# A change to a kernel

A Trainium2 kernel in Tile. Each change is traced through the code before it is run; then its result is given, and at the end why.

## The inputs

From the reference program:

~~~python
D_MODEL = 1024
BATCH = 1
SEQ = 256
DEPTH = 4
N_MIXERS = 3
MOBA_HEADS = 8
MOBA_HEAD_DIM = D_MODEL // MOBA_HEADS
MOBA_BLOCK = 256
MOBA_TOPK = 3
MOBA_Q_BLOCK = 64
SCONV_WIDTH = 3
GDN_HEADS = 8
GDN_HEAD_DIM = D_MODEL // GDN_HEADS
GDN_CONV_WIDTH = 4
GDN_CHUNK = 64
FFN_DIM = 2816
FFN_CONV_WIDTH = 3
NORM_EPS = 1e-6
NEG_INF = -1e30
N_MOBA = (DEPTH + 2) // 3
N_SCONV = (DEPTH + 1) // 3
N_GDN = DEPTH // 3
kernel_name = 'hybrid_moba_shortconv_gdn_convffn'
_drawn_inputs = setup_inputs
def setup_inputs(seed: int = 0) -> dict:
    key = jax.random.key(seed)
    ks = jax.random.split(key, 24)
    f32 = jnp.float32
    d = D_MODEL
    def dense(k, shape):
        return jax.random.normal(k, shape, f32) * (shape[-2] ** -0.5)
    def gain(k, shape):
        return 1.0 + 0.02 * jax.random.normal(k, shape, f32)
    def conv(k, shape):
        return jax.random.normal(k, shape, f32) * (shape[-2] ** -0.5)
    dt = jnp.exp(jax.random.uniform(ks[14], (N_GDN, GDN_HEADS), f32, math.log(1e-3), math.log(1e-1)))
    return {
        'x': jax.random.normal(ks[0], (BATCH, SEQ, d), f32),
        'mix_norm': gain(ks[1], (DEPTH, d)),
        'ffn_norm': gain(ks[2], (DEPTH, d)),
        'final_norm': gain(ks[3], (d,)),
        'moba_w_qkv': dense(ks[4], (N_MOBA, d, 3 * d)),
        'moba_w_o': dense(ks[5], (N_MOBA, d, d)),
        'sconv_w_in': dense(ks[6], (N_SCONV, d, 3 * d)),
        'sconv_conv': conv(ks[7], (N_SCONV, SCONV_WIDTH, d)),
        'sconv_w_out': dense(ks[8], (N_SCONV, d, d)),
        'gdn_w_in': dense(ks[9], (N_GDN, d, 4 * d + 2 * GDN_HEADS)),
        'gdn_conv': conv(ks[10], (N_GDN, GDN_CONV_WIDTH, 3 * d)),
        'gdn_a_log': jnp.log(jax.random.uniform(ks[11], (N_GDN, GDN_HEADS), f32, 1.0, 16.0)),
        'gdn_dt_bias': dt + jnp.log(-jnp.expm1(-dt)),
        'gdn_norm': gain(ks[12], (N_GDN, GDN_HEAD_DIM)),
        'gdn_w_o': dense(ks[13], (N_GDN, d, d)),
        'ffn_w_up': dense(ks[15], (DEPTH, d, 2 * FFN_DIM)),
        'ffn_conv': conv(ks[16], (DEPTH, FFN_CONV_WIDTH, 2 * FFN_DIM)),
        'ffn_w_down': dense(ks[17], (DEPTH, FFN_DIM, d)),
    }
def setup_inputs(seed=0):
    import zlib
    import numpy as np
    out = dict(_drawn_inputs(seed))
    spreads = {}
    factors = {}
    for name, (base, spread) in spreads.items():
        noise = np.random.default_rng([zlib.crc32(name.encode()), seed]).standard_normal(out[name].shape)
        drawn = base * np.exp(spread * noise) if base else spread * noise
        out[name] = jnp.asarray(drawn.astype(out[name].dtype))
    for name, factor in factors.items():
        out[name] = (out[name] * factor).astype(out[name].dtype)
    return out
~~~

## The kernel

This version passes the check below.

~~~python
from contextlib import ExitStack
import numpy as np
import concourse.bass as bass
import concourse.tile as tile
from concourse import mybir
from concourse._compat import with_exitstack
F32 = mybir.dt.float32
F32R = mybir.dt.float32r
AF = mybir.ActivationFunctionType
ALU = mybir.AluOpType
PSUM = bass.MemoryType.PSUM
P = 128
D = 1024
T = 256
DEPTH = 4
KB = D // P
H = 8
FFN = 2816
FB = FFN // P
EPS = 1e-6
CH = 8
CW = CH * P
N_MOBA, N_SCONV, N_GDN = 2, 1, 1
G_H = 4
BLK = 16
NB = 10
GDN_FILL = "q0 q1 q2 q3 q4 q5 q6 q7 v0 v1 v2 v3 z0 z1 z2 z3"
TILE = 0.327
LAG = 2.0
LQ, LI1, LI2, LV, LO = 6.0, 7.0, 10.0, 6.0, 6.0
PV_MIX = 0
PV_FFN = PV_MIX + DEPTH * KB
PV_FIN = PV_FFN + DEPTH * KB
PV_SC = PV_FIN + KB
PV_GC = PV_SC + 3 * KB
PV_FC = PV_GC + 4 * 3 * KB
PV_GN = PV_FC + DEPTH * 3 * 2 * FB
PV_N = PV_GN + 1
C_ID = 0
C_ONE = C_ID + P
C_BASE = C_ONE + P
C_TRI = C_BASE + 3 * P
C_NEG = C_TRI + P
C_BD = C_NEG + P
C_LV = C_BD + P
C_ST = C_LV + P
C_N = C_ST + 2 * H
def constants():
    i = np.arange(P)
    c = np.zeros((P, C_N), np.float32)
    c[:, C_ID:C_ID + P] = np.eye(P)
    c[:, C_ONE:C_ONE + P] = 1.0
    dist0 = i[:, None] - i[None, :]
    dist1 = P + i[:, None] - np.arange(2 * P)[None, :]
    base = np.concatenate([dist0, dist1], 1).astype(np.float32)
    c[:, C_BASE:C_BASE + 3 * P] = np.where(base >= 0, base, 1e33)
    c[:, C_TRI:C_TRI + P] = i[:, None] <= i[None, :]
    c[:, C_NEG:C_NEG + P] = np.where(i[None, :] >= i[:, None], 0.0, -1e30)
    c[:, C_ST:C_ST + 2 * H] = i[:, None] % (2 * H) == np.arange(2 * H)[None, :]
    c[:, C_BD:C_BD + P] = i[:, None] // BLK == i[None, :] // BLK
    c[:, C_LV:C_LV + P] = (c[:, C_BD:C_BD + P] == 0) & (i[:, None] // BLK == i[None, :] // BLK + 1) \
        & (i[:, None] // BLK % 2 == 1)
    return c
class Stream:
    RAW, AHEAD, FINE = 4, 4, 2
    def __init__(self, nc, pool, dram, n):
        self.nc, self.pool, self.dram, self.n = nc, pool, dram, n
        self.raw, self.parts = {}, {}
        self.loaded = self.split = self.piece = 0
        self.at = 0
    def pieces(self, c):
        n = 2 if c < self.FINE else 1
        return [slice(i * CW // n, (i + 1) * CW // n) for i in range(n)]
    def load_piece(self):
        c = self.loaded
        if c < self.n:
            if self.piece == 0:
                self.raw[c] = self.pool.tile([P, CW], F32, name="wraw", bufs=self.RAW)
            s = self.pieces(c)[self.piece]
            self.nc.sync.dma_start(out=self.raw[c][:, s], in_=self.dram[c][:, s])
            self.piece += 1
            if self.piece == len(self.pieces(c)):
                self.loaded, self.piece = c + 1, 0
    def load(self):
        c = self.loaded
        while self.loaded == c and c < self.n:
            self.load_piece()
    def convert(self):
        c = self.split
        if c < self.n:
            while self.loaded <= c:
                self.load()
            raw = self.raw.pop(c)
            hi = self.pool.tile([P, CW], F32R, name="whi", bufs=self.AHEAD + 1)
            lo = self.pool.tile([P, CW], F32R, name="wlo", bufs=self.AHEAD + 1)
            for s in self.pieces(c):
                self.nc.scalar.copy(hi[:, s], raw[:, s])
                self.nc.vector.tensor_sub(lo[:, s], raw[:, s], hi[:, s].bitcast(F32))
            self.parts[c] = (hi, lo)
            self.split += 1
            self.load()
    def take(self, n=1):
        c, o = divmod(self.at, CH)
        if o == 0:
            self.parts.pop(c - 1, None)
            while self.split < min(self.n, c + self.AHEAD):
                self.convert()
        self.at += n
        hi, lo = self.parts[c]
        s = slice(o * P, (o + n) * P)
        return hi[:, s], lo[:, s]
class Weave:
    def __init__(self):
        self.t, self.done, self.steps = 0.0, {}, []
    def set(self, name, lag=0.0):
        self.done[name] = self.t + lag
    def add(self, step):
        self.steps.append([self.t, step])
    def due(self, at):
        return max((self.done.get(n, 1e9) for n in at), default=self.t) if isinstance(at, tuple) else at
    def pump(self):
        while True:
            step = next((s for s in self.steps if self.due(s[0]) <= self.t), None)
            if step is None:
                return
            try:
                cost, wait = next(step[1])
                self.t += cost
                step[0] = wait if isinstance(wait, tuple) else self.t + wait
            except StopIteration:
                self.steps.remove(step)
    def until(self, at):
        while self.due(at) > self.t:
            self.t = min([self.due(at)] + [self.due(s[0]) for s in self.steps])
            assert self.t < 1e9, (at, [s[0] for s in self.steps])
            self.pump()
    def run(self, fill):
        for f in fill:
            if isinstance(f, tuple):
                self.until(f)
            else:
                self.t += f
            self.pump()
        while self.steps:
            self.until(min(self.due(s[0]) for s in self.steps))
            self.pump()
@with_exitstack
def trunk(ctx: ExitStack, tc: tile.TileContext, xT, wstream, pvec, cst, wba, hv, out, stop=99):
    nc = tc.nc
    V, S, G = nc.vector, nc.scalar, nc.gpsimd
    keep = ctx.enter_context(tc.tile_pool(name="keep", bufs=1))
    wpool = ctx.enter_context(tc.tile_pool(name="wpool", bufs=1))
    psum = ctx.enter_context(tc.tile_pool(name="psum", bufs=1, space=PSUM))
    tmp = ctx.enter_context(tc.tile_pool(name="tmp", bufs=2))
    x = keep.tile([P, KB, T], F32, name="x")
    xht = keep.tile([P, KB, T], F32R, name="xh")
    xlt = keep.tile([P, KB, T], F32R, name="xl")
    xh, xl = [[z[:, k, :] for k in range(KB)] for z in (xht, xlt)]
    pv = keep.tile([P, PV_N], F32, name="pv")
    cs = keep.tile([P, C_N], F32, name="cs")
    half8 = keep.tile([P, 2, 8], F32, name="half8")
    V.memset(half8[:, 0], -0.5)
    V.memset(half8[:, 1], 0.5)
    warm = keep.tile([P, 8], F32, name="warm")
    S.activation(warm, half8[:, 0], AF.Square)
    ws = Stream(nc, wpool, wstream, wstream.shape[0])
    nc.sync.dma_start(out=pv[:, :PV_SC], in_=pvec[:, :PV_SC])
    for k in range(0, KB, 2):
        nc.sync.dma_start(out=x[:, k:k + 2], in_=xT[:, k:k + 2])
        ws.load_piece()
    nc.sync.dma_start(out=cs[:, :C_TRI], in_=cst[:, :C_TRI])
    ws.load()
    nc.sync.dma_start(out=pv[:, PV_SC:], in_=pvec[:, PV_SC:])
    ws.load()
    nc.sync.dma_start(out=cs[:, C_TRI:], in_=cst[:, C_TRI:])
    class Tensor:
        last = None
        def matmul(self, *a, **k):
            self.last = nc.tensor.matmul(*a, **k)
        def transpose(self, *a, **k):
            self.last = nc.tensor.transpose(*a, **k)
    PE = Tensor()
    def after(inst):
        tc.add_manual_dep(inst.ins, PE.last.ins.name, mybir.DependencyInfo(
            mybir.DependencyClass.NoSync, mybir.DependencyReason.SCHED_ONLY), reason="a DMA's latency")
    ident = cs[:, C_ID:C_ID + P]
    tri = cs[:, C_TRI:C_TRI + P]
    ones = cs[:, C_ONE:C_ONE + P]
    def bank(tag, bufs=4):
        return psum.tile([P, 512], F32, name=tag, bufs=bufs)
    def col(c):
        return pv[:, c:c + 1]
    sums = []
    def feed(n, gain, square=True):
        xn = x[:, n, :]
        if gain is not None:
            S.activation(xh[n], xn, AF.Copy, scale=col(gain + n))
            V.scalar_tensor_tensor(xl[n], xn, col(gain + n), xh[n].bitcast(F32),
                                   op0=ALU.mult, op1=ALU.subtract)
        if square:
            squares(n)
    def squares(n):
        if n == 0:
            sums.clear()
        sq = tmp.tile([P, T], F32, name="sq", bufs=5)
        S.activation(sq, x[:, n, :], AF.Square)
        if 0 < n < KB - 2:
            G.tensor_add(sums[0], sums[0], sq)
        else:
            sums.append(sq)
    wv = Weave()
    ctx.enter_context(tc.manual_schedule(engines={mybir.EngineType.PE}))
    class Norm:
        def steps(self):
            wv.done.pop("norm", None)
            if not sums:
                for n in range(KB):
                    squares(n)
            ps = bank("sm")
            for i, sq in enumerate(sums):
                for j in range(2):
                    PE.matmul(ps[:, j:j + 1], lhsT=sq[:, j * P:(j + 1) * P], rhs=ones[:, 0:1],
                              start=(i == 0 and j == 0), stop=(i == 2), skip_group_check=True)
            ms = tmp.tile([P, 2], F32, name="ms")
            V.tensor_scalar(ms, ps[:, 0:2], 1.0 / D, EPS, op0=ALU.mult, op1=ALU.add)
            self.rt = tmp.tile([P, 2], F32, name="rt")
            G.tensor_tensor(self.rt, ms, half8[:, 0, 0:2], op=ALU.pow)
            yield 0.3, 1.5 * LAG
            pb = bank("sm")
            for j in range(2):
                PE.matmul(pb[:, j * P:(j + 1) * P], lhsT=self.rt[:, j:j + 1].to_broadcast([P, P]), rhs=ident,
                          start=True, stop=True)
            self.rb = tmp.tile([P, T], F32, name="rb")
            S.copy(self.rb, pb[:, :T])
            self.rb2 = self.rb.unsqueeze(1).to_broadcast([P, 2, T])
            wv.set("norm")
            yield 0.45, 0
    def product(ps, n, rh, rl, ks=None):
        for k in range(n):
            wh, wl = ws.take()
            PE.matmul(ps, lhsT=wh, rhs=rh[k], start=(k == 0), stop=False, skip_group_check=True)
            PE.matmul(ps, lhsT=wh, rhs=rl[k], start=False, stop=False, skip_group_check=True)
            PE.matmul(ps, lhsT=wl, rhs=rh[k], start=False, stop=(k == n - 1), skip_group_check=True)
            yield TILE
    def product2(ps, ks, n, rh, rl):
        for k in ks:
            for g in range(2):
                wh, wl = ws.take()
                po = ps[:, g * T:(g + 1) * T]
                first, last = k == 0 and g == 0, k == n - 1
                PE.matmul(po, lhsT=wh, rhs=rh[k], start=first, stop=False, skip_group_check=True)
                PE.matmul(po, lhsT=wh, rhs=rl[k], start=False, stop=False, skip_group_check=True)
                PE.matmul(po, lhsT=wl, rhs=rh[k], start=False, stop=last, skip_group_check=True)
            yield 2 * TILE
    def pairs(z):
        return z.rearrange("p (g t) -> p g t", g=2)
    def residual(n_k, rh, rl, gain, parts=1, needs=None):
        pss = {}
        for i in range(parts):
            ks = range(i * n_k // parts, (i + 1) * n_k // parts)
            if needs:
                yield needs[i]
            for n in range(0, KB, 2):
                if i == 0:
                    pss[n] = bank("mm")
                yield from product2(pss[n], ks, n_k, rh, rl)
                if i == parts - 1:
                    xn = x[:, n:n + 2, :]
                    V.tensor_add(xn, xn, pairs(pss[n]))
                    feed(n, gain)
                    feed(n + 1, gain)
    def split(dst_h, dst_l, src):
        S.copy(dst_h, src)
        V.tensor_sub(dst_l, src, dst_h.bitcast(F32))
    def conv(y, u, taps):
        S.activation(y, u, AF.Copy, scale=col(taps[0]))
        for d, c in enumerate(taps[1:], 1):
            V.scalar_tensor_tensor(y[:, d:], u[:, :T - d], col(c), y[:, d:], op0=ALU.mult, op1=ALU.add)
    def ffn(l, gain):
        base = PV_FC + l * 3 * 2 * FB
        nm = Norm()
        with tc.tile_pool(name=f"ffn{l}", bufs=1) as pool:
            ah = pool.tile([P, FB, T], F32R, name="ah")
            al = pool.tile([P, FB, T], F32R, name="al")
            def gate(j, ps):
                yield 0, ("norm",)
                u = pool.tile([P, 2, T], F32, name="u", bufs=2)
                V.tensor_mul(u, pairs(ps), nm.rb2)
                y = pool.tile([P, 2, T], F32, name="y", bufs=2)
                for g in range(2):
                    conv(y[:, g, :], u[:, g, :],
                         [base + k * 2 * FB + g * FB + j for k in (2, 1, 0)])
                S.activation(y[:, 0, :], y[:, 0, :], AF.Silu)
                a = pool.tile([P, T], F32, name="a", bufs=2)
                V.tensor_mul(a, y[:, 0, :], y[:, 1, :])
                split(ah[:, j, :], al[:, j, :], a)
            def fill():
                for j in range(FB):
                    ps = bank("mm")
                    yield from product2(ps, range(KB), KB, xh, xl)
                    if j == 0:
                        wv.add(nm.steps())
                    wv.add(gate(j, ps))
                yield from residual(FB, [ah[:, j, :] for j in range(FB)], [al[:, j, :] for j in range(FB)], gain)
            wv.run(fill())
    def moba(gain):
        scale = P ** -0.5
        nm = Norm()
        with tc.tile_pool(name="moba", bufs=1) as pool:
            rq = pool.tile([P, 2, T], F32, name="rq")
            pT = pool.tile([P, H, 3, P], F32, name="pT")
            v = pool.tile([P, 2, D], F32, name="v")
            oh = pool.tile([P, H, T], F32R, name="oh")
            ol = pool.tile([P, H, T], F32R, name="ol")
            rows = (slice(0, P), slice(P, 3 * P))
            def head(h, ps):
                yield 0, ("norm",)
                if h == 0:
                    V.tensor_scalar(rq[:, 0, :], nm.rb, -scale, None, op0=ALU.mult)
                    V.tensor_copy(rq[:, 1, :], nm.rb)
                qk = pool.tile([P, 2, T], F32, name="qk", bufs=2)
                V.tensor_mul(qk, pairs(ps), rq)
                nb = pool.tile([P, 3 * P], F32, name="nb", bufs=2)
                S.mul(nb, cs[:, C_BASE:C_BASE + 3 * P], 2.0 ** -(h + 1))
                yield 0, LAG
                sc = bank("sm")
                PE.matmul(sc[:, :P], lhsT=qk[:, 0, :P], rhs=qk[:, 1, :P], start=True, stop=True)
                PE.matmul(sc[:, P:3 * P], lhsT=qk[:, 0, P:], rhs=qk[:, 1, :], start=True, stop=True)
                p = pool.tile([P, 3 * P], F32, name="p", bufs=2)
                st = pool.tile([P, 6], F32, name="st", bufs=2)
                for i, s in enumerate(rows):
                    V.tensor_tensor_reduce(out=p[:, s], in0=sc[:, s], in1=nb[:, s], scale=1.0, scalar=3e38,
                                           op0=ALU.add, op1=ALU.min, accum_out=st[:, i:i + 1])
                    S.activation(p[:, s], p[:, s], AF.Exp, bias=st[:, i:i + 1], scale=-1.0,
                                 accum_out=st[:, 2 + i:3 + i])
                V.reciprocal(st[:, 4:6], st[:, 2:4])
                for i, s in enumerate(rows):
                    V.tensor_scalar(p[:, s], p[:, s], st[:, 4 + i:5 + i], None, op0=ALU.mult)
                yield 0.65, 2.5 * LAG
                pt = bank("sm")
                for i in range(3):
                    PE.transpose(pt[:, i * P:(i + 1) * P], p[:, i * P:(i + 1) * P], ident)
                S.copy(pT[:, h].rearrange("p a b -> p (a b)"), pt[:, :3 * P])
                wv.set(f"p{h}", LAG)
                yield 0.16, 0
            def mix(half, pss):
                for t in range(2):
                    S.activation(v[:, t, half * 512:(half + 1) * 512], pss[t], AF.Copy, scale=nm.rt[:, t:t + 1])
                yield 0, LAG
                for h in range(4 * half, 4 * half + 4):
                    yield 0, (f"p{h}",)
                    po = bank("sm")
                    hs = slice(h * P, (h + 1) * P)
                    PE.matmul(po[:, :T], lhsT=v[:, 0, hs], rhs=pT[:, h, 0:2, :], start=True, stop=False)
                    PE.matmul(po[:, P:T], lhsT=v[:, 1, hs], rhs=pT[:, h, 2, :], start=False, stop=True)
                    split(oh[:, h, :], ol[:, h, :], po[:, :T])
                    yield 0.65, 0
                wv.set(f"o{half}", LAG)
            def fill():
                for n in list(wv.done):
                    if n != "norm":
                        wv.done.pop(n)
                for h in range(H):
                    ps = bank("mm")
                    yield from product2(ps, range(KB), KB, xh, xl)
                    if h == 0:
                        wv.add(nm.steps())
                    wv.add(head(h, ps))
                for half in range(2):
                    pss = [bank("mm") for _ in range(2)]
                    for k in range(KB):
                        wh, wl = ws.take(4)
                        for t in range(2):
                            th, tl = xh[k][:, t * P:(t + 1) * P], xl[k][:, t * P:(t + 1) * P]
                            PE.matmul(pss[t], lhsT=th, rhs=wh, start=(k == 0), stop=False)
                            PE.matmul(pss[t], lhsT=tl, rhs=wh, start=False, stop=False)
                            PE.matmul(pss[t], lhsT=th, rhs=wl, start=False, stop=(k == KB - 1))
                        yield 4 * TILE
                    wv.add(mix(half, pss))
                yield from residual(H, [oh[:, h, :] for h in range(H)], [ol[:, h, :] for h in range(H)], gain,
                                    parts=2, needs=[("o0",), ("o1",)])
            wv.run(fill())
    def sconv(gain):
        nm = Norm()
        with tc.tile_pool(name="sconv", bufs=1) as pool:
            r2 = pool.tile([P, T], F32, name="r2")
            yh = pool.tile([P, KB, T], F32R, name="yh")
            yl = pool.tile([P, KB, T], F32R, name="yl")
            def gate(j, pcx, pb):
                yield 0, ("norm",)
                if j == 0:
                    V.tensor_mul(r2, nm.rb, nm.rb)
                c = pool.tile([P, T], F32, name="c", bufs=2)
                V.tensor_mul(c, pcx[:, :T], r2)
                V.tensor_mul(c, c, pcx[:, T:])
                y = pool.tile([P, T], F32, name="y", bufs=2)
                conv(y, c, [PV_SC + k * KB + j for k in (2, 1, 0)])
                V.tensor_mul(y, y, nm.rb)
                V.tensor_mul(y, y, pb[:, :T])
                split(yh[:, j, :], yl[:, j, :], y)
            def fill():
                for j in range(KB):
                    pcx, pb = bank("mm"), bank("mm")
                    yield from product2(pcx, range(KB), KB, xh, xl)
                    if j == 0:
                        wv.add(nm.steps())
                    yield from product(pb[:, :T], KB, xh, xl)
                    wv.add(gate(j, pcx, pb))
                yield from residual(KB, [yh[:, j, :] for j in range(KB)], [yl[:, j, :] for j in range(KB)], gain)
            wv.run(fill())
    def gdn(gain):
        nm = Norm()
        NS = 2 * G_H
        with tc.tile_pool(name="gdn", bufs=1) as pool, \
                tc.tile_pool(name="gdn_dram", bufs=2, space=bass.MemoryType.DRAM) as dram:
            wb = pool.tile([P, KB, 2 * H], F32, name="wb")
            hp = pool.tile([P, 2 * H], F32, name="hp")
            nc.sync.dma_start(out=wb, in_=wba)
            nc.sync.dma_start(out=hp, in_=hv)
            ws2 = pool.tile([P, KB, 4 * H], F32R, name="ws2")
            S.copy(ws2[:, :, :2 * H], wb)
            V.tensor_sub(ws2[:, :, 2 * H:], wb, ws2[:, :, :2 * H].bitcast(F32))
            bt = pool.tile([P, 2, H], F32, name="bt")
            g = pool.tile([P, 2, H], F32, name="g")
            gc = pool.tile([P, 3, H], F32, name="gc")
            dl = pool.tile([P, H], F32, name="dl")
            eg = pool.tile([P, H], F32, name="eg")
            neg = pool.tile([P, H], F32, name="neg")
            yh, yl = {}, {}
            def big(dt=F32):
                return pool.tile([P, NS, P], dt, name="big", bufs=NB)
            def taps(q, h):
                return [PV_GC + k * 3 * KB + q * KB + h for k in (3, 2, 1, 0)]
            def gates():
                e = pool.tile([P, 2, H], F32, name="e")
                ea = pool.tile([P, H], F32, name="ea")
                pg = bank("sm")
                for k in range(KB):
                    PE.matmul(pg[:4 * H, :T], lhsT=ws2[:, k, :], rhs=xh[k], start=(k == 0), stop=False)
                    PE.matmul(pg[:4 * H, :T], lhsT=ws2[:, k, :], rhs=xl[k], start=False, stop=(k == KB - 1))
                yield 1.75, ("norm",)
                gs = pool.tile([4 * H, T], F32, name="gs")
                S.copy(gs, pg[:4 * H, :T])
                yield 0, LAG
                pba = bank("sm")
                for t in range(2):
                    PE.matmul(pba[:, t * 16:(t + 1) * 16], lhsT=gs[:, t * P:(t + 1) * P],
                              rhs=cs[:4 * H, C_ST:C_ST + 2 * H], start=True, stop=True)
                for t in range(2):
                    V.tensor_scalar(bt[:, t, :], pba[:, t * 16:t * 16 + H], nm.rt[:, t:t + 1], None, op0=ALU.mult)
                    V.scalar_tensor_tensor(g[:, t, :], pba[:, t * 16 + H:t * 16 + 16], nm.rt[:, t:t + 1], hp[:, H:],
                                           op0=ALU.mult, op1=ALU.add)
                yield 0.1, 0
                S.activation(bt, bt, AF.Exp, scale=-1.0)
                S.activation(e, g, AF.Abs)
                S.activation(e, e, AF.Exp, scale=-1.0)
                S.activation(ea, hp[:, :H], AF.Exp)
                S.activation(e, e, AF.Ln, bias=1.0)
                V.tensor_scalar(bt, bt, 1.0, None, op0=ALU.add)
                V.reciprocal(bt, bt)
                V.scalar_tensor_tensor(g, g, 0.0, e, op0=ALU.max, op1=ALU.add)
                V.scalar_tensor_tensor(g, g, -1.0, ea.unsqueeze(1).to_broadcast([P, 2, H]),
                                       op0=ALU.mult, op1=ALU.mult)
                yield 0, 5 * LAG
                pg = bank("sm")
                PE.matmul(pg[:, 0:2 * H], lhsT=tri, rhs=g.rearrange("p a b -> p (a b)"), start=True, stop=False,
                          skip_group_check=True)
                PE.matmul(pg[:, 2 * H:3 * H], lhsT=ones, rhs=g[:, 0, :], start=False, stop=True,
                          skip_group_check=True)
                V.tensor_copy(gc.rearrange("p a b -> p (a b)"), pg[:, :3 * H])
                V.tensor_sub(dl, gc[:, 2, :], gc[:, 0, :])
                S.activation(dl, dl, AF.Exp)
                S.activation(eg, gc[:, 1, :], AF.Exp)
                V.tensor_scalar(neg, eg, -1.0, None, op0=ALU.mult)
                wv.set("gates")
                yield 0.1, LAG
                for s in halves:
                    yield from decays(s)
            class Half:
                def __init__(self, h0):
                    self.h0, self.y = h0, []
            def decays(s):
                s.dt = big().rearrange("p (a t) i -> p a t i", t=2)
                for a2 in range(0, G_H, 2):
                    pd = bank("sm")
                    for q in range(4):
                        h, t = s.h0 + a2 + q // 2, q % 2
                        PE.matmul(pd[:, q * P:(q + 1) * P], lhsT=g[:, t, h:h + 1].to_broadcast([P, P]),
                                  rhs=tri, start=True, stop=True)
                    for q in range(4):
                        a, t = a2 + q // 2, q % 2
                        V.scalar_tensor_tensor(s.dt[:, a, t, :], pd[:, q * P:(q + 1) * P],
                                               gc[:, t, s.h0 + a:s.h0 + a + 1], cs[:, C_NEG:C_NEG + P],
                                               op0=ALU.subtract, op1=ALU.add)
                    yield 0.9, 0
                S.activation(s.dt, s.dt, AF.Exp)
                wv.set(f"d{s.h0}")
            def queries_keys(h, ps):
                yield 0, ("norm",)
                u = pool.tile([P, 2, T], F32, name="u", bufs=4)
                V.tensor_mul(u, pairs(ps), nm.rb2)
                y = pool.tile([P, 2, T], F32, name="yqk", bufs=H)
                for q in range(2):
                    conv(y[:, q, :], u[:, q, :], taps(q, h))
                yield 0, (f"d{G_H}",)
                S.activation(y, y, AF.Silu)
                halves[h // G_H].y.append(y)
                wv.set(f"q{h}", LQ)
            def lengths(s):
                s.kt = pool.tile([P, G_H, P], F32, name="kt", bufs=2)
                s.rn = pool.tile([P, 2, NS], F32, name="rn", bufs=2)
                sj = pool.tile([P, 2, NS], F32, name="sj", bufs=2)
                sw = pool.tile([P, G_H], F32, name="sw", bufs=2)
                sm = pool.tile([P, 2, NS], F32, name="sums", bufs=2)
                for a in range(G_H):
                    yield 0, (f"q{s.h0 + a}",)
                    pt = bank("sm")
                    for i in range(4):
                        q, t = divmod(i, 2)
                        PE.transpose(pt[:, i * P:(i + 1) * P], s.y[a][:, q, t * P:(t + 1) * P], ident)
                    S.copy(s.kt[:, a, :], pt[:, 2 * P:3 * P])
                    for i in range(4):
                        q, t = divmod(i, 2)
                        m = 2 * a + t
                        jk = pool.tile([P, P], F32, name="jk", bufs=1)
                        S.activation(jk, pt[:, i * P:(i + 1) * P], AF.Square, accum_out=sm[:, q, m:m + 1])
                    yield 0.22, 0
                yield 0, ("gates",)
                V.tensor_scalar(sj[:, 0, :], sm[:, 0, :], EPS, float(P), op0=ALU.add, op1=ALU.mult)
                V.tensor_scalar(sj[:, 1, :], sm[:, 1, :], EPS, None, op0=ALU.add)
                for q in (1, 0):
                    G.tensor_tensor(s.rn[:, q, :], sj[:, q, :], half8[:, q, :], op=ALU.pow)
                s.sk = pool.tile([P, NS], F32, name="sk", bufs=2)
                V.reciprocal(s.sk, sj[:, 1, :])
                sk = s.sk.rearrange("p (a t) -> p t a", t=2)
                V.tensor_mul(sk, sk, bt[:, :, s.h0:s.h0 + G_H])
                V.tensor_mul(sw, sk[:, 0, :], dl[:, s.h0:s.h0 + G_H])
                V.tensor_mul(s.kt, s.kt, sw.unsqueeze(2).to_broadcast([P, G_H, P]))
                wv.set(f"l{s.h0}")
            def systems(s):
                s.aq = pool.tile([P, NS, 2, P], F32, name="aq", bufs=2)
                yield 0, (f"d{s.h0}",)
                for a in range(G_H):
                    y = s.y[a]
                    pk = bank("sm")
                    for t in range(2):
                        ts = slice(t * P, (t + 1) * P)
                        PE.matmul(pk[:, t * T:(t + 1) * T], lhsT=y[:, 1, ts], rhs=y[:, 0:2, ts],
                                  start=True, stop=True)
                    for t in range(2):
                        m = 2 * a + t
                        V.scalar_tensor_tensor(s.aq[:, m], pk[:, t * T:(t + 1) * T].rearrange(
                            "p (q i) -> p q i", q=2), s.sk[:, m:m + 1],
                            s.dt[:, a, t, :].unsqueeze(1).to_broadcast([P, 2, P]), op0=ALU.mult, op1=ALU.mult)
                    yield 0.87, 0.5 * LAG
                nb = P // BLK
                row = (BLK * P + BLK) * nb
                d1 = dram.tile([NS * row], F32, name="d1")
                nc.sync.dma_start(
                    out=d1.rearrange("(m x) -> m x", m=NS)[:, :P * P].rearrange("m (p c) -> p m c", p=P),
                    in_=s.aq[:, :, 1, :])
                s.d1 = d1
            def invert(s):
                nb, d1 = P // BLK, s.d1
                bl = pool.tile([NS * nb, BLK, BLK], F32, name="bl", bufs=1)
                with nc.allow_non_contiguous_dma(reason="16 values of a block's row"):
                    nc.sync.dma_start(
                        out=bl, in_=d1.rearrange("(q y) -> q y", q=NS * nb)[:, :BLK * P]
                        .rearrange("q (j c) -> q j c", j=BLK)[:, :, :BLK])
                xb = pool.tile([NS * nb, BLK, BLK], F32, name="xb", bufs=1)
                xm = pool.tile([NS * nb, BLK, BLK], F32, name="xm", bufs=1)
                G.memset(xb, 0.0)
                G.memset(xb.rearrange("p j i -> p (j i)")[:, ::BLK + 1], 1.0)
                yield 0, LI1
                after(V.tensor_scalar(xb[:, 0, 1:], bl[:, 0, 1:], -1.0, None, op0=ALU.mult))
                for k in range(1, BLK - 1):
                    n, r = k + 1, BLK - 1 - k
                    V.tensor_mul(xm[:, :n, :r], xb[:, :n, k:k + 1].to_broadcast([NS * nb, n, r]),
                                 bl[:, k:k + 1, k + 1:].to_broadcast([NS * nb, n, r]))
                    V.tensor_sub(xb[:, :n, k + 1:], xb[:, :n, k + 1:], xm[:, :n, :r])
                d2 = dram.tile([NS, nb, BLK, BLK], F32, name="d2")
                nc.sync.dma_start(out=d2.rearrange("m b j i -> (m b) j i"), in_=xb)
                xc = pool.tile([P, NS, BLK], F32, name="xc", bufs=1)
                with nc.allow_non_contiguous_dma(reason="16 values of a block's row"):
                    nc.sync.dma_start(out=xc, in_=d2.rearrange("m b j i -> (b j) m i"))
                s.xt = big()
                yield 0, LI2
                after(V.tensor_mul(s.xt.rearrange("p m (b i) -> p m b i", b=nb),
                             xc.unsqueeze(2).to_broadcast([P, NS, nb, BLK]),
                             cs[:, C_BD:C_BD + P].rearrange("p (b i) -> p b i", b=nb).unsqueeze(1)
                             .to_broadcast([P, NS, nb, BLK])))
                yield 0, LAG
            def upright(s):
                for m0 in range(0, NS, 4):
                    px = bank("sm")
                    for m in range(4):
                        PE.transpose(px[:, m * P:(m + 1) * P], s.xt[:, m0 + m, :], ident)
                    S.copy(s.xi[:, m0:m0 + 4, :].rearrange("p m i -> p (m i)"), px)
                yield 0.44, LAG
            def join16(s):
                s.xi = big()
                yield from upright(s)
                pms = {}
                for m0 in range(0, NS, 4):
                    pp = bank("sm")
                    for m in range(4):
                        PE.matmul(pp[:, m * P:(m + 1) * P], lhsT=s.aq[:, m0 + m, 1, :], rhs=s.xi[:, m0 + m, :],
                                  start=True, stop=True)
                    pms[m0] = pool.tile([P, 4, P], F32, name="m4", bufs=6)
                    V.tensor_mul(pms[m0], pp.rearrange("p (m i) -> p m i", m=4),
                                 cs[:, C_LV:C_LV + P].unsqueeze(1).to_broadcast([P, 4, P]))
                    yield 0.87, LAG / 2
                for m0 in range(0, NS, 4):
                    xt = s.xt[:, m0:m0 + 4, :]
                    pzt = bank("sm")
                    for m in range(4):
                        PE.matmul(pzt[:, m * P:(m + 1) * P], lhsT=pms[m0][:, m, :], rhs=xt[:, m, :],
                                  start=True, stop=True)
                    V.tensor_sub(xt, xt, pzt.rearrange("p (m i) -> p m i", m=4))
                    yield 0.87, LAG / 2
                yield from upright(s)
            def join_half(s, n, starts, lower):
                pp, pzt = bank("sm"), bank("sm")
                cols = lambda z, m: z[:, m * n:(m + 1) * n]
                wide = lambda z: z.rearrange("p (m i) -> p m i", m=NS)
                for b in starts:
                    up, dn = slice(b, b + n), slice(b + n, b + 2 * n)
                    for m in range(NS):
                        PE.matmul(cols(pp[dn], m), lhsT=s.aq[up, m, 1, dn], rhs=s.xi[up, m, up],
                                  start=True, stop=True)
                pm = pool.tile([P, NS, n], F32, name="m4", bufs=6)
                for b in starts:
                    dn = slice(b + n, b + 2 * n)
                    S.mul(pm[dn], wide(pp[dn, :NS * n]), -1.0)
                yield 0.43 * len(starts) * n / 32, LAG
                for b in starts:
                    up, dn = slice(b, b + n), slice(b + n, b + 2 * n)
                    for m in range(NS):
                        PE.matmul(cols(pzt[up], m), lhsT=pm[dn, m, :], rhs=s.xt[dn, m, dn], start=True, stop=True)
                    S.copy(s.xt[up, :, dn], wide(pzt[up, :NS * n]))
                    if b in lower:
                        pz = bank("sm")
                        for m in range(NS):
                            PE.matmul(cols(pz[dn], m), lhsT=s.xt[dn, m, dn], rhs=pm[dn, m, :],
                                      start=True, stop=True)
                        S.copy(s.xi[dn, :, up], wide(pz[dn, :NS * n]))
                yield 0.43 * (len(starts) + len(lower)) * n / 32, LAG
            def values(h, ps):
                s, a = halves[h // G_H], h % G_H
                yield 0, ("norm",)
                if a == 0:
                    s.r = big().rearrange("p (t a) i -> p t a i", t=2)
                u = pool.tile([P, 2, T], F32, name="u", bufs=4)
                V.tensor_mul(u, pairs(ps), nm.rb2)
                y = pool.tile([P, 2, T], F32, name="u", bufs=4)
                for q in range(2):
                    conv(y[:, q, :], u[:, q, :], taps(2, h + q))
                S.activation(y, y, AF.Silu)
                yield 0, LV
                yield 0, (f"l{s.h0}",)
                pt = bank("sm")
                for i in range(4):
                    q, t = divmod(i, 2)
                    PE.transpose(pt[:, i * P:(i + 1) * P], y[:, q, t * P:(t + 1) * P], ident)
                for i in range(4):
                    q, t = divmod(i, 2)
                    m = 2 * (a + q) + t
                    S.activation(s.r[:, t, a + q, :], pt[:, i * P:(i + 1) * P], AF.Copy,
                                 scale=s.rn[:, 1, m:m + 1])
                wv.set(f"v{h}", LAG)
                yield 0.22, 0
            def solve(s, t):
                pw = bank("sm")
                for a in range(G_H):
                    PE.matmul(pw[:, a * P:(a + 1) * P], lhsT=s.xt[:, 2 * a + t, :], rhs=s.r[:, t, a, :],
                              start=True, stop=True)
                w = pool.tile([P, G_H, P], F32, name="m4", bufs=6)
                S.copy(w.rearrange("p a i -> p (a i)"), pw)
                return w
            def scores(s, t, w):
                po = bank("sm")
                for a in range(G_H):
                    PE.matmul(po[:, a * P:(a + 1) * P], lhsT=s.aq[:, 2 * a + t, 0, :], rhs=w[:, a, :],
                              start=True, stop=True)
                return po
            def finish(s, t, o):
                if t == 0:
                    s.og = big().rearrange("p (a t) i -> p a t i", t=2)
                jk = pool.tile([P, P], F32, name="jk", bufs=1)
                f = pool.tile([P, 2, G_H], F32, name="f", bufs=2)
                for a in range(G_H):
                    m = 2 * a + t
                    S.activation(jk, o[:, a, :], AF.Square, scale=s.rn[:, 0, m:m + 1],
                                 accum_out=f[:, 0, a:a + 1])
                V.tensor_scalar(f[:, 0, :], f[:, 0, :], 1.0 / P, EPS, op0=ALU.mult, op1=ALU.add)
                G.tensor_tensor(f[:, 1, :], f[:, 0, :], half8[:, 0, :G_H], op=ALU.pow)
                V.tensor_mul(f[:, 1, :], f[:, 1, :], s.rn[:, 0, :].rearrange("p (a t) -> p t a", t=2)[:, t, :])
                on = pool.tile([P, G_H, P], F32, name="m4", bufs=6)
                V.tensor_mul(on, o, f[:, 1, :].unsqueeze(2).to_broadcast([P, G_H, P]))
                yield 0, 2 * LAG
                pt = bank("sm")
                for a in range(G_H):
                    PE.transpose(pt[:, a * P:(a + 1) * P], on[:, a, :], ident)
                S.copy(s.og[:, :, t, :], pt.rearrange("p (a i) -> p a i", a=G_H))
                if t == 1:
                    wv.set(f"f{s.h0}")
                yield 0.22, 0
            def half(s):
                yield from lengths(s)
                yield from systems(s)
                yield from invert(s)
                yield from join16(s)
                yield from join_half(s, 32, (0, 64), (0,))
                yield from join_half(s, 64, (0,), ())
                yield 0, (f"v{s.h0}", f"v{s.h0 + 2}")
                w = solve(s, 0)
                yield 0.87, LAG
                pst = bank("sm")
                for a in range(G_H):
                    PE.matmul(pst[:, a * P:(a + 1) * P], lhsT=s.kt[:, a, :], rhs=w[:, a, :], start=True, stop=True)
                st = pool.tile([P, G_H, P], F32, name="m4", bufs=6)
                S.copy(st.rearrange("p a i -> p (a i)"), pst)
                po = scores(s, 0, w)
                yield 1.74, LAG / 2
                wv.add(finish(s, 0, po.rearrange("p (a i) -> p a i", a=G_H)))
                ps = bank("sm")
                for a in range(G_H):
                    PE.matmul(ps[:, a * P:(a + 1) * P], lhsT=s.y[a][:, 1, P:], rhs=st[:, a, :],
                              start=True, stop=True)
                for a in range(G_H):
                    h = s.h0 + a
                    V.scalar_tensor_tensor(s.r[:, 1, a, :], ps[:, a * P:(a + 1) * P], neg[:, h:h + 1],
                                           s.r[:, 1, a, :], op0=ALU.mult, op1=ALU.add)
                pq = bank("sm")
                for a in range(G_H):
                    PE.matmul(pq[:, a * P:(a + 1) * P], lhsT=s.y[a][:, 0, P:], rhs=st[:, a, :],
                              start=True, stop=True)
                qs = pool.tile([P, G_H, P], F32, name="m4", bufs=6)
                V.tensor_mul(qs, pq.rearrange("p (a i) -> p a i", a=G_H),
                             eg[:, s.h0:s.h0 + G_H].unsqueeze(2).to_broadcast([P, G_H, P]))
                yield 1.74, LAG
                w = solve(s, 1)
                yield 0.87, LAG
                po = scores(s, 1, w)
                V.tensor_add(qs, qs, po.rearrange("p (a i) -> p a i", a=G_H))
                yield 0.87, LAG
                yield from finish(s, 1, qs)
                for h in range(s.h0, s.h0 + G_H, 2):
                    yield 0, (f"z{h}", f"f{s.h0}")
                    output(h)
                wv.set(f"o{s.h0 // G_H}", LO)
            zs = {}
            def gate(h, ps):
                yield 0, ("norm",)
                z = zs[h] = pool.tile([P, 2, T], F32, name="z", bufs=4)
                V.tensor_mul(z, pairs(ps), nm.rb2)
                S.activation(z, z, AF.Silu)
                wv.set(f"z{h}")
            def output(h):
                n, a = divmod(h, G_H)
                if a == 0:
                    yh[n], yl[n] = [big(F32R).rearrange("p (a t) i -> p a (t i)", t=2) for _ in range(2)]
                    for b in range(G_H):
                        yhs[h + b], yls[h + b] = yh[n][:, b, :], yl[n][:, b, :]
                z = zs.pop(h)
                o2 = halves[n].og[:, a:a + 2].rearrange("p a t i -> p a (t i)")
                V.scalar_tensor_tensor(z, o2, col(PV_GN), z, op0=ALU.mult, op1=ALU.mult)
                split(yh[n][:, a:a + 2, :], yl[n][:, a:a + 2, :], z)
            halves = [Half(0), Half(G_H)]
            yhs, yls = {}, {}
            def fill():
                for n in list(wv.done):
                    if n != "norm":
                        wv.done.pop(n)
                for job in GDN_FILL.split():
                    n = int(job[1:])
                    ps = bank("mm")
                    yield from product2(ps, range(KB), KB, xh, xl)
                    if job == "q0":
                        wv.add(nm.steps())
                        wv.add(gates())
                        wv.add(half(halves[0]))
                        wv.add(half(halves[1]))
                    wv.add({"q": queries_keys, "v": values, "z": gate}[job[0]](n if job[0] == "q" else 2 * n, ps))
                yield from residual(KB, yhs, yls, gain, parts=2, needs=[("o0",), ("o1",)])
            wv.run(fill())
    for n in range(KB):
        feed(n, PV_MIX, square=False)
    subs = []
    for l in range(DEPTH):
        kind = l % 3
        subs.append((lambda g, l=l, kind=kind: moba(g) if kind == 0 else sconv(g) if kind == 1
                     else gdn(g), PV_FFN + l * KB))
        subs.append((lambda g, l=l: ffn(l, g), PV_MIX + (l + 1) * KB if l + 1 < DEPTH else None))
    for n, (f, g) in enumerate(subs):
        if n >= stop:
            break
        f(g)
    if stop < 99:
        nc.sync.dma_start(out=out, in_=x)
        return
    nm = Norm()
    wv.add(nm.steps())
    wv.run([])
    fin = ctx.enter_context(tc.tile_pool(name="fin", bufs=4))
    for n in range(KB):
        o = fin.tile([P, T], F32, name="o")
        V.scalar_tensor_tensor(o, x[:, n, :], col(PV_FIN + n), nm.rb, op0=ALU.mult, op1=ALU.mult)
        (nc.sync if n % 2 else nc.scalar).dma_start(out=out[:, n], in_=o)
def tiles(w, cols):
    k = w.shape[0] // P
    t = w.reshape(k, P, w.shape[1] // P, P).transpose(2, 0, 1, 3)
    return t[np.asarray(cols)].reshape(-1, P, P)
def turns(t, n, g):
    return t.reshape(-1, g, n, P, P).transpose(0, 2, 1, 3, 4)
def parted(t):
    return t.reshape(KB // 2, 2, KB // 2, 2, P, P).transpose(1, 0, 2, 3, 4, 5)
def pack(t):
    return t.reshape(-1, CH, P, P).transpose(0, 2, 1, 3).reshape(-1, P, CW)
def layout(a):
    a = {k: np.asarray(v) for k, v in a.items()}
    parts = []
    n_of = [0, 0, 0]
    for l in range(DEPTH):
        kind = l % 3
        j = n_of[kind]
        n_of[kind] += 1
        if kind == 0:
            w = a["moba_w_qkv"][j]
            parts.append(pack(turns(tiles(w, [c for h in range(H) for c in (h, H + h)]), KB, 2)))
            v = w[:, 2 * D:].reshape(KB, P, 2, 4, P).transpose(2, 0, 3, 1, 4).reshape(-1, P, P)
            parts.append(pack(v))
            parts.append(pack(parted(turns(tiles(a["moba_w_o"][j], range(KB)), KB, 2))))
        elif kind == 1:
            w = a["sconv_w_in"][j]
            cx = turns(tiles(w, [c for i in range(KB) for c in (KB + i, 2 * KB + i)]), KB, 2)
            b = tiles(w, range(KB)).reshape(KB, KB, P, P)
            parts.append(pack(np.concatenate([cx.reshape(KB, 2 * KB, P, P), b], 1)))
            parts.append(pack(turns(tiles(a["sconv_w_out"][j], range(KB)), KB, 2)))
        else:
            w = a["gdn_w_in"][j][:, :4 * D]
            cols = []
            for job in GDN_FILL.split():
                n = int(job[1:])
                cols += {"q": [n, H + n], "v": [2 * H + 2 * n, 2 * H + 2 * n + 1],
                         "z": [3 * H + 2 * n, 3 * H + 2 * n + 1]}[job[0]]
            parts.append(pack(turns(tiles(w, cols), KB, 2)))
            parts.append(pack(parted(turns(tiles(a["gdn_w_o"][j], range(KB)), KB, 2))))
        parts.append(pack(turns(tiles(a["ffn_w_up"][l], [c for i in range(FB) for c in (i, FB + i)]), KB, 2)))
        parts.append(pack(turns(tiles(a["ffn_w_down"][l], range(KB)), FB, 2)))
    cols = lambda z: z.reshape(-1, P).T
    pvec = np.concatenate([cols(a[k]) for k in ("mix_norm", "ffn_norm", "final_norm", "sconv_conv",
                                                "gdn_conv", "ffn_conv", "gdn_norm")], 1)
    return {
        "xT": np.ascontiguousarray(a["x"][0].T.reshape(KB, P, T).transpose(1, 0, 2)),
        "wstream": np.concatenate(parts, 0),
        "pvec": np.ascontiguousarray(pvec),
        "cst": constants(),
        "wba": np.ascontiguousarray(a["gdn_w_in"][0][:, 4 * D:].reshape(KB, P, 2 * H).transpose(1, 0, 2)),
        "hv": np.ascontiguousarray(np.broadcast_to(
            np.concatenate([a["gdn_a_log"][0], a["gdn_dt_bias"][0]])[None], (P, 2 * H))),
    }
def kernel(**inputs):
    import concourse.bacc as bacc
    from concourse.bass_utils import run_bass_kernel_spmd
    arrays = layout(inputs)
    nc = bacc.Bacc("TRN2", target_bir_lowering=False, num_devices=1)
    args = [nc.dram_tensor(n, v.shape, mybir.dt.from_np(v.dtype), kind="ExternalInput").ap()
            for n, v in arrays.items()]
    args.append(nc.dram_tensor("out", (P, KB, T), F32, kind="ExternalOutput").ap())
    with tile.TileContext(nc) as tc:
        trunk(tc, *args)
    r = run_bass_kernel_spmd(nc, [arrays], core_ids=[0])
    got = r.results[0]["out"]
    return np.ascontiguousarray(got.transpose(1, 0, 2).reshape(D, T).T)[None]
~~~

## The check

Each version is built for the chip and then run in the instruction-level simulator with its race detector on. The run must end, and the outputs must be finite and agree with the reference within bounds. A version can fail by a data race, a semaphore race, a deadlock, NaN or inf, wrong values, a read of memory that it has not written, or a refusal by the build. The simulator fills memory that was never written with NaN and refuses most reads of bytes that still belong to an earlier tile. Tile gives a tile its slot at its first write; tiles of one tag take their slots in the order in which the code first writes them, while other ready work may be reordered; a deadlock over slots is found when the kernel is built.

## Change 1, to the kernel above

~~~diff
--- before.py
+++ after.py
@@ -27,7 +27,7 @@
 GDN_FILL = "q0 q1 q2 q3 q4 q5 q6 q7 v0 v1 v2 v3 z0 z1 z2 z3"
 TILE = 0.327
 LAG = 2.0
-LQ, LI1, LI2, LV, LO = 6.0, 7.0, 10.0, 6.0, 6.0
+LQ, LI1, LI2, LV, LO = 6.0, 7.0, 16.0, 6.0, 6.0
 PV_MIX = 0
 PV_FFN = PV_MIX + DEPTH * KB
 PV_FIN = PV_FFN + DEPTH * KB
@@ -572,12 +572,12 @@
                 G.memset(xb, 0.0)
                 G.memset(xb.rearrange("p j i -> p (j i)")[:, ::BLK + 1], 1.0)
                 yield 0, LI1
-                after(V.tensor_scalar(xb[:, 0, 1:], bl[:, 0, 1:], -1.0, None, op0=ALU.mult))
+                G.tensor_scalar(xb[:, 0, 1:], bl[:, 0, 1:], -1.0, None, op0=ALU.mult)
                 for k in range(1, BLK - 1):
                     n, r = k + 1, BLK - 1 - k
-                    V.tensor_mul(xm[:, :n, :r], xb[:, :n, k:k + 1].to_broadcast([NS * nb, n, r]),
+                    G.tensor_mul(xm[:, :n, :r], xb[:, :n, k:k + 1].to_broadcast([NS * nb, n, r]),
                                  bl[:, k:k + 1, k + 1:].to_broadcast([NS * nb, n, r]))
-                    V.tensor_sub(xb[:, :n, k + 1:], xb[:, :n, k + 1:], xm[:, :n, :r])
+                    G.tensor_sub(xb[:, :n, k + 1:], xb[:, :n, k + 1:], xm[:, :n, :r])
                 d2 = dram.tile([NS, nb, BLK, BLK], F32, name="d2")
                 nc.sync.dma_start(out=d2.rearrange("m b j i -> (m b) j i"), in_=xb)
                 xc = pool.tile([P, NS, BLK], F32, name="xc", bufs=1)
~~~

### Trace

1. The hunks in order.
 - `LI2` goes from 10.0 to 16.0. It is read only in `yield 0, LI2` inside `invert`.
 - The first `V.tensor_scalar` on `xb`, reading `bl`, moves to `G` and loses its `after(...)` wrapper.
 - The 14 pairs of `V.tensor_mul` and `V.tensor_sub` on `xm`, `xb`, `bl` move to `G`. No tag, shape, bank or buffer count changes.

2. `LI2`. `Weave.pump` uses the wait to compute `step[0] = self.t + wait`, so a larger value moves later PE work behind more fill. Does a named wait become unmeetable? `until` asserts `self.t < 1e9`. `residual` yields `("o0",)` and `("o1",)`, which `half` sets after `output`; `until` advances `t` to the next due step, so 6 more units per half end as a later time, not as 1e9. The names `f0`, `f4`, `z0` to `z6` are set by steps that stay queued. This closes on `self.t = min([self.due(at)] + ...)`.

3. Could later trace order create a slot deadlock? Tag `big` has NB = 10 slots. First writes: `s.dt` twice, `s.r` per half in `values`, `s.xt`, `s.xi`, `s.og` per half, then `yh`, `yl` per half: 5 per half without y, 10 in all, then 4 more for the outputs. Allocation 11 is `yh[0]`, or `yl[0]` if half 1 has not yet written `s.og`.
 - Slots are reused in order of first write; the eleventh reuses whatever is released, and `dt` of both halves is last read in `systems`. `dt` of half 0 and 1 are dead once both `systems` steps have run, before either half's `invert`.
 - If half 0 outputs before half 1 has written `s.og`, `yh[0]`, `yl[0]` are allocations 10 and 11 and need at most a released `dt`. The remaining `og`, `yh[1]`, `yl[1]` take `dt`, and half 0's `xt`, `xi`, `r`, whose readers are traced before half 0's output. All closes on reads that precede the new writes.

4. Tag `m4`, 6 slots. `join16` holds `pms` for m0 = 0 and 4: two per half, so four with both halves. Later `w`, `st`, `qs`, `on` peak near three or four per half. Could both halves' peaks now coincide? Both halves shift by the same 6.0. In `half`, `st` and `w` are read before `qs`; `qs` is live through `w = solve(s, 1)` and `finish`'s `on`. Worst per half is `qs`, the first `finish`'s `on` and the `w` of `solve(s, 1)`: 3. Two halves give about 6 to 7 only if aligned, while `lengths` ties half 1 to `q4` to `q7`, well after half 0's `q0` to `q3`. The `gates` and `d4` waits pull both halves together, though, so separation in time is not proved here; the readers of older slots are `S` and `V` instructions or PE ones already in trace order when written. The residue is small.

5. PSUM tag `sm`, 4 slots. `join_half` takes `pp` and `pzt` together, but `pzt` gets its slot at its first matmul, after the `yield`. Between, the other half may allocate one or two. At most `pp` of each half is read by `S.mul` before the yield, so those slots release without later PE work. In `half`, `po` passed to `finish` is read by `finish`'s first segment at the next pump. Closed for `sm`.

6. Removal of `after`. It adds a NoSync, SCHED_ONLY edge from `PE.last`; it only places the vector instruction in the schedule. Data order into `bl` comes from tracked dependencies on the DMA. The second `after`, on the write of `s.xt`, remains. Since PE is manually scheduled and G is not, G may reach the first `tensor_scalar` early and wait for the DMA. Does G then block something the DMA needs? `bl` depends on `d1`, which depends on `s.aq` from V and PE. G work ahead of them, such as `G.tensor_tensor` for `rt` and `rn`, is traced earlier. If G waits in queue while half 1's `rn` follows, half 0's `d1` needs no half 1 result. No cycle.

7. Operand legality on G. `xb`, `xm`, `bl` are SBUF tiles with NS*nb = 64 partitions, so the GPSIMD ban on PSUM, stated in the Trainium skill's PSUM page, is not touched. Broadcast inputs have step 0: at k = 1, n = 2, r = 14; `xb[:, :2, 1:2]` widened to [64, 2, 14], `bl[:, 1:2, 2:]` to the same. At k = 7: n = 8, r = 8. At k = 14: n = 15, r = 1, `bl[:, 14:15, 15:]`. All inside 16x16. fp32 add, subtract, mult are elementwise; the passing code runs `G.tensor_add` and a G `tensor_tensor`.

8. Back-to-back G reads after writes: `xm` written, then read; `xb` written, read at the next k. The Trainium skill's GPSIMD page warns about partitions another core wrote; here each core keeps the same partitions, and Tile emits needed waits. `G.memset(xb...)` precedes on the same engine. `xb[:, :n, k+1:]` updates in place element by element, same address, so no overlap shift.

9. Values. Arithmetic stays fp32 with identical operands and order. `d2`'s DMA waits on the last G subtraction; `xc` waits on `d2`. `xb`, `xm`, `bl` with bufs=1: half 1's `G.memset(xb)` waits for half 0's DMA to `d2`, issued from sync. Half 1's `bl` load waits for half 0's last G multiply, while half 0's `d2` store is traced earlier on sync. If half 1's `bl` load were traced before half 0's G loop, a cycle would need half 0's loop to wait on it. Half gaps: LI1 = 7.0 is unchanged, so that interleaving is the same as before except for the LI2 shift, which comes after the loop.

10. Forecast. No certain fault was found. The riskiest access is the G chain on `bl` and `xb` shared across halves by bufs=1, closed by tracked dependencies and the unchanged `yield 0, LI1`; the `m4` slots under a later `LI2` are the remaining doubt. The version should pass, with a changed time only.

Verdict before the run: it passes the check (chance of passing: 84 in 100).

### Result

The version passed the check.

## Why change 1 passed

A near version failed with a data race:

~~~text
RaceCondition: Single-core race (core 0)
READ(xm_7918) without proper synchronization with prior op WRITE(xm_7918) which is DVE instruction #817, but this READ is only synchronized with DVE instructions through #816.
Prior Instruction I-8029 : DVE TensorTensor out=[dt.float32@xm_7918_set:[[256, 64], [16, 2], [1, 14]]] in=[dt.float32@xb_7917_set+1:[[256, 64], [16, 2], [0, 14]], dt.float32@bl_7915_set+18:[[256, 64], [0, 2], [1, 14]]] op=AluOpType.mult 
Current Instruction I-8030 : DVE TensorTensor out=[dt.float32@xb_7917_set+2:[[256, 64], [16, 2], [1, 14]]] in=[dt.float32@xb_7917_set+2:[[256, 64], [16, 2], [1, 14]], dt.float32@xm_7918_set:[[256, 64], [16, 2], [1, 14]]] op=AluOpType.subtract 
~~~

From that version to this one:

~~~diff
--- before.py
+++ after.py
@@ -28,5 +28,5 @@
 TILE = 0.327
 LAG = 2.0
-LQ, LI1, LI2, LV, LO = 6.0, 7.0, 10.0, 6.0, 6.0
+LQ, LI1, LI2, LV, LO = 6.0, 7.0, 16.0, 6.0, 6.0
 PV_MIX = 0
 PV_FFN = PV_MIX + DEPTH * KB
@@ -573,11 +573,10 @@
                 G.memset(xb.rearrange("p j i -> p (j i)")[:, ::BLK + 1], 1.0)
                 yield 0, LI1
-                after(V.tensor_scalar(xb[:, 0, 1:], bl[:, 0, 1:], -1.0, None, op0=ALU.mult))
-                with tc.tile_critical():
-                    for k in range(1, BLK - 1):
-                        n, r = k + 1, BLK - 1 - k
-                        V.tensor_mul(xm[:, :n, :r], xb[:, :n, k:k + 1].to_broadcast([NS * nb, n, r]),
-                                     bl[:, k:k + 1, k + 1:].to_broadcast([NS * nb, n, r]))
-                        V.tensor_sub(xb[:, :n, k + 1:], xb[:, :n, k + 1:], xm[:, :n, :r])
+                G.tensor_scalar(xb[:, 0, 1:], bl[:, 0, 1:], -1.0, None, op0=ALU.mult)
+                for k in range(1, BLK - 1):
+                    n, r = k + 1, BLK - 1 - k
+                    G.tensor_mul(xm[:, :n, :r], xb[:, :n, k:k + 1].to_broadcast([NS * nb, n, r]),
+                                 bl[:, k:k + 1, k + 1:].to_broadcast([NS * nb, n, r]))
+                    G.tensor_sub(xb[:, :n, k + 1:], xb[:, :n, k + 1:], xm[:, :n, :r])
                 d2 = dram.tile([NS, nb, BLK, BLK], F32, name="d2")
                 nc.sync.dma_start(out=d2.rearrange("m b j i -> (m b) j i"), in_=xb)
~~~

The easiest break is the serial chain, which moves whole from `V` to `G`: `G.tensor_mul(xm[:, :n, :r], ...)` writes `xm`, and the next `G.tensor_sub` reads it and updates `xb`, which the next multiply reads. These lines stand in the plain loop, so Tile tracks each dependency and adds the semaphores.

The near version put the same loop in `with tc.tile_critical():`, where synchronization is custom and none was written. Its message shows the result: I-8030 reads `xm` from DVE instruction #817, I-8029, while synchronized only through #816. Its sizes, [2, 14], are k = 1. The Trainium skill's VectorE page says the DRAIN does not make such a same-engine read safe. Change 1 differs from that version by dropping the critical section, by moving to `G`, by dropping the first `after` and by the larger `LI2`. The message ties to the critical section; a `G` loop inside the section is not run.

`LI2` = 16.0 also lengthens the gap between tracing the load of `xc` (bufs=1) and its read. By a rough hand count of `Weave`, half 0 reads it near 65, while half 1 cannot load its own until about 75, because `lengths` needs `q7`.

On a chip. No chip run of this version is shown, and a pass in the simulator leaves that open.

The trace in hindsight. Step 8 decided it, with its words that Tile emits the needed waits.

Step 3 is false in "before either half's `invert`". Half 0 goes from its own `systems` straight to `invert`, near 42 by the same rough count; half 1's `systems` comes near 60, after `q7`.

Step 4 is false in "The `gates` and `d4` waits pull both halves together". `d4` is set near 28, before the projection for `q4` ends, so it holds back only `q0` to `q3`; a gap of roughly 25 units remains.

Step 9 named `xb`, `xm` and `bl` but left out `xc`, the bufs=1 tile whose trace interval `LI2` directly widens.

The pass settles, for this build and simulator run, the `m4` slot doubt and the legality of the `G` operands.

To carry over. When a serial loop changes engine, check that every write-then-read pair stays outside `tc.tile_critical()` or is covered by a wait or an explicit drain. When a trace delay such as `LI2` grows, check each bufs=1 tile written before it and read after it.
